# A change to a kernel

A Trainium2 kernel in raw Bass. Each change is traced through the code before it is run; then its result is given, and at the end why.

## The inputs

From the reference program:

~~~python
D_MODEL = 1024
BATCH = 1
SEQ = 512
DEPTH = 2
CTX_LEN = 256
GRID_W = 64
DEEPNORM_ALPHA = (2.0 * DEPTH) ** 0.25
DEEPNORM_BETA = (8.0 * DEPTH) ** -0.25
LN_EPS = 1e-6
SSD_HEAD_DIM = 64
D_SSD = D_MODEL
SSD_HEADS = D_SSD // SSD_HEAD_DIM
SSD_GROUPS = 4
SSD_HPG = SSD_HEADS // SSD_GROUPS
SSD_STATE = 128
SSD_CHUNK = 128
CONV_W = 5
CONV_CH = D_SSD + 2 * SSD_GROUPS * SSD_STATE
POOL_GROUPS = 4
POOL_CH = D_MODEL // 8
POOL_WINDOWS = (2, 4, 8, 16)
POOL_OUT = D_MODEL // POOL_GROUPS
PEER_HEADS = 8
N_KEYS = 128
N_EXPERTS = N_KEYS * N_KEYS
PEER_TOPK = 16
PEER_QDIM = 256
D_HALF = PEER_QDIM // 2
PEER_BLOCK = 128
COL_B = D_SSD
COL_C = COL_B + SSD_GROUPS * SSD_STATE
COL_DTF = COL_C + SSD_GROUPS * SSD_STATE
COL_DTB = COL_DTF + SSD_HEADS
SCAN_COLS = COL_DTB + SSD_HEADS
COL_Z = SCAN_COLS
COL_POOL = COL_Z + D_SSD
COL_GP = COL_POOL + POOL_GROUPS * POOL_CH
COL_GS = COL_GP + D_MODEL
W_IN_COLS = COL_GS + D_MODEL
~~~

The reference program's inputs, by name, type and shape:

~~~text
x: float32 [1, 512, 1024]
c: float32 [1, 1024]
ctx: float32 [1, 256, 1024]
c_ctx: float32 [1024]
w_mod: float32 [2, 1024, 6144]
b_mod: float32 [2, 6144]
w_in: float32 [2, 1024, 5664]
conv_w: float32 [2, 5, 2048]
conv_b: float32 [2, 2048]
a_log: float32 [2, 2, 16]
dt_bias: float32 [2, 2, 16]
d_skip: float32 [2, 16]
ssd_norm_g: float32 [2, 1024]
w_ssd_out: float32 [2, 1024, 1024]
pool_w: float32 [2, 4, 128, 256]
pool_scale: float32 [2, 1024]
w_o: float32 [2, 1024, 1024]
ln_g: float32 [2, 2, 1024]
ln_b: float32 [2, 2, 1024]
w_q: float32 [2, 1024, 2048]
sub_keys: float32 [2, 8, 2, 128, 128]
u_tab: float32 [2, 16384, 1024]
v_tab: float32 [2, 16384, 1024]
~~~

## The kernel

This version passes the check below. Parts that the changes do not touch are left out, as marked.

~~~python
from contextlib import ExitStack
import numpy as np
import concourse.bass as bass
from concourse import mybir
F32 = mybir.dt.float32
U32 = mybir.dt.uint32
F32R = mybir.dt.float32r
ALU = mybir.AluOpType
ACT = mybir.ActivationFunctionType
AX_X = mybir.AxisListType.X
LATENT, CONTEXT = 0, 1
P = 128
D = 1024
KT = D // P
DEPTH = 2
SEQ, CTX_LEN, GRID_W = 512, 256, 64
ALPHA = (2.0 * DEPTH) ** 0.25
EPS = 1e-6
HEADS, HEAD_DIM, GROUPS = 16, 64, 4
HPG = HEADS // GROUPS
GW = HPG * HEAD_DIM
CONV_W = 5
SCAN_TILES = 16
X_TILES, B_TILES = 8, 4
POOL_WINDOWS = (2, 4, 8, 16)
PEER_HEADS, N_KEYS, TOPK = 8, 128, 16
# ... lines 27 to 30 left out
WIDE = 256
PC_CONV, PC_BIAS, PC_SCALE, PC_NORM, PC_N = 0, 80, 96, 104, 112
# ... lines 33 to 36 left out
WIDE_SLOTS = 3
# ... lines 38 to 42 left out
RING = 8
NJ = 2
QUAD = P // NJ
RANKS = 16 // NJ
PAD = 8
NEG = -3.0e38
A_HT, A_XTOK, A_BT, A_CT, A_BTOK, A_ZS, A_HIN, A_SCR, A_ROWS = 0, 4096, 8192, 10240, 12288, 14336, 18432, 24576, 32000
A_TMP = A_HIN + 4096
# ... lines 51 to 55 left out
HALF = SEQ // 2
class Bag:
    pass
class Signal:
    def __init__(self, k, name):
        self.sem = k.ctx.enter_context(k.nc.semaphore(name))
        self.base = 0
    def at(self, n):
        return self.base + n
    def advance(self, n):
        self.base += n
def setup(nc, ctx, io):
    k = Bag()
    k.nc, k.ctx, k.io, k.wide_plan, k.wide_next = nc, ctx, io, [], 0
    k.used_up = 0
    k.free, k.place, k.sig, k.pre = SBUF_FREE, {}, {}, {}
# ... lines 72 to 82 left out
    k.gates = alias("pooled_gates", [P, 8, SEQ], "wide_high", dt=F32)
    k.rows = alias("norm_rows", [P, 2, D], "wide_high", NJ * D, dt=F32)
    k.ident = sb("identity", [P, P])
# ... lines 86 to 92 left out
    k.hfin = sb("final_states", [P, 2, D])
    k.arena = sb("arena", [P, ARENA])
# ... lines 95 to 101 left out
    k.ps = ctx.enter_context(nc.psum_tensor("banks", [P, 8, BANK], F32))
# ... lines 103 to 106 left out
    k.mod_used = Signal(k, "mod_used")
# ... lines 108 to 111 left out
    k.mod_parts = Signal(k, "mod_parts")
# ... lines 113 to 128 left out
    k.turn_copied = Signal(k, "turn_copied")
# ... lines 130 to 134 left out
    k.dt_vec = Signal(k, "dt_vec")
    k.dt_act = Signal(k, "dt_act")
    k.cum_ready = Signal(k, "cum_ready")
    k.xs_ready = Signal(k, "xs_ready")
    k.state_ready = Signal(k, "state_ready")
    k.state_added = Signal(k, "state_added")
# ... lines 141 to 157 left out
    k.mixed_ready = Signal(k, "mixed_ready")
    k.gp_proj = Signal(k, "gp_proj")
    k.gp_sig = Signal(k, "gp_sig")
    k.yp_proj = Signal(k, "yp_proj")
# ... lines 162 to 175 left out
    for name in ("top_ready", "soft_done", "picked", "matched", "chosen", "spread", "idx_ready", "gate_copied",
                 "masks_ready", "dots", "lhs_ready", "slot_free", "acc_ready", "acc_read", "copy_proj", "copy_ready"):
        k.sig[name] = Signal(k, name)
    (k.top_ready, k.soft_done, k.picked, k.matched, k.chosen, k.spread, k.idx_ready, k.gate_copied, k.masks_ready,
     k.dots, k.lhs_ready, k.slot_free, k.acc_ready, k.acc_read, k.copy_proj, k.copy_ready) = k.sig.values()
    k.stored = Signal(k, "stored")
    k.decay_ready = Signal(k, "decay_ready")
    k.cum_turned = Signal(k, "cum_turned")
    k.cum_moved = Signal(k, "cum_moved")
    k.cum_kept = Signal(k, "cum_kept")
    k.sums_landed = [Signal(k, f"sums_landed{i}") for i in range(4)]
    k.dt_parts = Signal(k, "dt_parts")
    k.dt_moved = Signal(k, "dt_moved")
    for name in ("turn", "h", "proj", "evac", "pad", "conv", "out"):
        k.pre[name] = Signal(k, "pre_" + name)
# ... lines 191 to 196 stand in the diff
    k.half_h = Signal(k, "half_h")
    k.half_proj = Signal(k, "half_proj")
    k.half_out = Signal(k, "half_out")
    k.half_kept = [Signal(k, f"half_kept{i}") for i in range(2)]
    k.pooled = Signal(k, "pooled")
    k.part_ready = Signal(k, "part_ready")
    k.part_kept = [Signal(k, f"part_kept{i}") for i in range(2)]
    k.wide_landed = [Signal(k, f"wide_landed{i}") for i in range(WIDE_SLOTS)]
# ... lines 205 to 207 left out
    out, at = [], 0
# ... lines 209 to 213 left out
def bc(ap, shape):
    return ap.unsqueeze(2).to_broadcast(shape)
def load_wides(k, sp, upto):
    upto = min(upto, len(k.wide_plan))
    while k.wide_next < upto:
        n = k.wide_next
        layer, block = k.wide_plan[n]
        if n >= WIDE_SLOTS:
            sp.wait_ge(k.wide_used.sem, n - WIDE_SLOTS + 1)
        sp.dma_start(k.wide[:, n % WIDE_SLOTS].rearrange("p t c -> p (t c)"),
                     k.io["wide"][layer, block]).then_inc(k.wide_landed[n % WIDE_SLOTS].sem, 16)
        k.wide_next += 1
def round_wides(k, act, last):
    while k.next_round <= last:
        n = k.next_round
        act.wait_ge(k.wide_landed[n % WIDE_SLOTS].sem, 16 * (n // WIDE_SLOTS + 1))
# ... lines 230 to 235 left out
def cut_wides(k, engine, last, unit=None):
# ... lines 237 to 253 left out
def finish_used(k, pe):
    if k.used_up:
        pe.drain().then_inc(k.wide_used.sem, k.used_up)
        k.used_up = 0
def keep_busy(k, bank, count):
    for _ in range(count):
        k.nc.tensor.matmul(k.ps[:, bank, 0:P], k.ident[:], k.ident[:], start=True, stop=True)
# ... lines 261 to 271 left out
        last = nc.tensor.matmul(out, ll, rh, start=False, stop=(kt == KT - 1))
# ... lines 273 to 281 left out
def modulate(k, act, v, T, at=0):
# ... lines 283 to 293 left out
def modulate_rest(k, dve, v, low, T, at=0):
# ... lines 295 to 306 left out
def stage_mods(k):
    nc, io = k.nc, k.io
# ... lines 309 to 312 left out
    mods = more_mods(k, 0, 0, brow, parts, 0, 1, n_blk)
    with nc.Block() as block:
        @block.sync
        def _(sp):
# ... lines 317 to 331 left out
        def _(act):
# ... lines 333 to 338 left out
        def _(pool):
# ... lines 340 to 343 left out
        def _(pe):
# ... lines 345 to 355 left out
def more_mods(k, layer, first, rows, parts, w0, rounds, per, alone=False):
    nc, io = k.nc, k.io
    ready0, used0, bias0, kept0 = k.mod_ready.base, k.mod_used.base, k.mod_bias.base, k.mod_kept.base
    parts0, moved0 = k.mod_parts.base, k.mod_moved.base
    parts = parts.rearrange("p (a c) -> p a c", a=2)
    span, count = per * WIDE, rounds * per
    bank = (lambda i: 7) if alone else (lambda i: 6 + i % 2)
    def load(sp, r):
        cut = slice(first * WIDE + r * span, first * WIDE + (r + 1) * span)
        if r:
            sp.wait_ge(k.mod_kept.sem, kept0 + 16 * r)
        sp.dma_start(rows[0:1, 0:span], io["b_mod"][0:1, layer, cut]).then_inc(k.mod_bias.sem, 16)
    def keep(sp, r):
        cut = slice(first * WIDE + r * span, first * WIDE + (r + 1) * span)
        sp.wait_ge(k.mod_used.sem, used0 + (r + 1) * per)
        sp.dma_start(io["mods"][layer, :, cut], rows[0:2, 0:span]).then_inc(k.mod_kept.sem, 16)
    def multiply(pe, i):
        if i < count:
            n = w0 + i
            pe.wait_ge(k.wide_landed[n % WIDE_SLOTS].sem, 16 * (n // WIDE_SLOTS + 1))
            if i >= 2 and not alone:
                pe.wait_ge(k.mod_used.sem, used0 + i - 1)
            for kt in range(KT):
                q = kt % 4
                last = nc.tensor.matmul(k.ps[32 * q:32 * q + 32, bank(i), 0:WIDE], k.csil[:, kt],
                                        k.wide[:, n % WIDE_SLOTS, kt], start=(kt < 4), stop=(kt >= 4))
                signal_used(k, last)
            last.then_inc(k.mod_parts.sem, 1)
            k.used_up += 1
        if i >= 1 and not alone:
            combine(pe, i - 1)
# ... lines 387 to 396 left out
    def take(act, i):
        move(act, i)
        if i >= 1:
            copy_out(act, i - 1)
# ... lines 401 to 413 left out
    m.load, m.keep, m.multiply, m.take, m.done, m.count = load, keep, multiply, take, done, count
# ... lines 415 to 423 left out
    (_, xtok, BT, CT, Btok, zs, hin, scr, pcols, hrow, wdt, modc, dts) = carve(
        k, 8 * 512, 4 * D, 4 * 512, 4 * 512, 4 * 512, 4 * D, 6 * D, A_ROWS - A_SCR, PC_N, HR_N, KT * 32, 16, 4 * 288)
    r = lambda ap, n: ap.rearrange("p (a b) -> p a b", a=n)
    v.xtok, v.BT, v.CT, v.Btok, v.zs = (r(xtok, 4), r(BT, 4), r(CT, 4), r(Btok, 4), r(zs, 4))
    v.hraw = r(k.arena[:, A_TMP:A_TMP + 2 * SEQ], 2)
    v.hin = hin.rearrange("p (d c e) -> p d c e", d=2, c=3)
    v.pcols, v.hrow, v.wdt, v.modc = pcols, hrow, r(wdt, KT), r(modc, 2)
    v.scr = scr
    v.raw_hin = hin
    v.dt, v.dta, v.e32, v.eac, v.dte, v.tmp32 = (r(dts[:, i * 128:(i + 1) * 128], 4) for i in range(6))
    v.cum = r(dts[:, 768:768 + 256], 4)
    v.ctot = r(dts[:, 1024:1024 + 128], 4)
# ... lines 436 to 439 left out
def stage_project(k, layer, stream, w0, full, kept=0):
    nc, io = k.nc, k.io
    T = SEQ if stream == 0 else CTX_LEN
    NT, tb = T // P, (2 if stream == 0 else 0)
# ... lines 444 to 448 left out
    mods = io["mods"][layer, stream]
# ... lines 450 to 456 left out
    decay = decay_steps(k, v, NT, 4)
# ... lines 458 to 463 left out
    with nc.Block() as block:
        @block.sync
        def _(sp):
            sp.dma_start(v.modc, mods[0:2 * D].rearrange("(a t p) -> p a t", a=2, p=P),
                         allow_slow_non_contiguous=True).then_inc(k.cols_loaded.sem, 16)
            sp.dma_start(v.pcols, io["pcols"][layer]).then_inc(k.loaded.sem, 16)
# ... lines 470 to 484 left out
        def _(pe):
            turn_tokens(k, pe, NT, tb)
            def turn(m):
                src = sx_or_bt(m)
# ... lines 489 to 535 left out
        def _(act):
# ... lines 537 to 584 left out
        def _(dve):
# ... lines 586 to 635 left out
def decay_steps(k, v, NT, bank):
# ... lines 637 to 651 left out
    def steps(dve):
        dve.wait_ge(k.dt_act.sem, act0 + 1)
        nc.vector.scalar_tensor_tensor(dt, dt, 0.0, v.tmp32[:, nt], ALU.max, ALU.add)
        dve.drain()
        ea = v.hrow[:, HR_ALOG:HR_ALOG + 32].unsqueeze(1).to_broadcast([P, NT, 32])
        nc.vector.scalar_tensor_tensor(v.dta[:, nt], dt, -1.0, ea, ALU.mult, ALU.mult).then_inc(k.dt_vec.sem, 1)
    def sums(pe):
        pe.wait_ge(k.dt_vec.sem, vec0 + 2)
        for t in range(NT):
            for d in range(2):
                nc.tensor.matmul(k.ps[:, bank, t * 64 + d * 16:t * 64 + d * 16 + 16], k.tri[:, d],
                                 v.dta[:, t, d * 16:d * 16 + 16], start=True, stop=True)
            last = nc.tensor.matmul(k.ps[:, bank, t * 64 + 32:t * 64 + 64], k.ones[:], v.dta[:, t],
                                    start=True, stop=True)
        last.then_inc(k.cum_ready.sem, 1)
    def rests(dve):
        dve.wait_ge(k.cum_ready.sem, cum0 + 1)
        nc.vector.tensor_copy(v.cum[:, nt], k.ps[:, bank, 0:NT * 64].rearrange("p (t c) -> p t c", c=64))
        dve.drain()
        nc.vector.tensor_tensor(v.e32[:, nt], v.cum[:, nt, 32:64], v.cum[:, nt, 0:32], ALU.subtract) \
            .then_inc(k.dt_vec.sem, 1)
# ... lines 673 to 677 left out
    def weights(dve):
        dve.wait_ge(k.dt_act.sem, act0 + 2)
        nc.vector.tensor_tensor(v.dte[:, nt], v.tmp32[:, nt], dt, ALU.mult)
    s = Bag()
    s.biased, s.logs, s.steps, s.sums, s.rests, s.decays, s.weights = biased, logs, steps, sums, rests, decays, weights
# ... lines 683 to 686 left out
def stage_states(k, layer, stream, w0=None, rows=True, mod_layer=0, first=0, count=0):
    nc, io = k.nc, k.io
    T = SEQ if stream == 0 else CTX_LEN
    NT = T // P
    v = mixer_views(k)
    xs = v.scr[:, 0:2 * D].rearrange("p (a b) -> p a b", a=2)
    hsum = v.scr[:, 2 * D:3 * D]
    ctx = stream == 1
    cum_rows = v.scr[0:32, 3 * D + 512:3 * D + 512 + T].rearrange("p (t c) -> p t c", t=NT)
    kept0 = k.cum_kept.base
    steps = [(d, t, o) for d in range(2)
             for o, t in enumerate(range(NT) if d == 0 else reversed(range(NT)))
             if ctx or o < NT - 1]
    mods = more_mods(k, mod_layer, first, k.gates[:].rearrange("p a c -> p (a c)"), v.scr[:, 3 * D:3 * D + 512], w0, 1, count) if count else None
    each = 3 if ctx else 1
    row0 = [x.base for x in k.sums_landed]
    with nc.Block() as block:
        @block.sync
        def _(sp):
            if mods:
                mods.load(sp, 0)
            if rows:
                sp.wait_ge(k.cum_moved.sem, k.cum_moved.at(1))
                sp.dma_start(io["cum"].rearrange("t r c -> r t c")[:, 0:NT], cum_rows).then_inc(k.cum_kept.sem, 16)
            if mods:
                load_wides(k, sp, w0 + 2 + WIDE_SLOTS)
            if rows:
                sp.wait_ge(k.cum_kept.sem, kept0 + 16)
# ... lines 715 to 720 left out
        def _(dve):
            heads = lambda ap: ap.rearrange("p (h e) -> p h e", h=HEADS)
            def scale_x(n):
                d, t, _ = steps[n]
                if n >= 2:
                    dve.wait_ge(k.state_ready.sem, k.state_ready.at(n - 1))
                nc.vector.tensor_tensor(heads(xs[:, n % 2]), heads(v.xtok[:, t]),
                                        bc(v.dte[:, t, d * 16:d * 16 + 16], [P, HEADS, HEAD_DIM]), ALU.mult) \
                    .then_inc(k.xs_ready.sem, 1)
            scale_x(0)
            for n, (d, t, o) in enumerate(steps):
# ... lines 732 to 735 left out
                src = (k.hfin[:, d] if not ctx else None) if o == 0 else v.hin[:, d, o - 1]
# ... lines 737 to 740 left out
                dve.wait_ge(k.state_ready.sem, k.state_ready.at(n + 1))
                st = k.ps[:, 2 + 2 * (n % 2):4 + 2 * (n % 2)].rearrange("p a b -> p (a b)")
# ... lines 743 to 746 left out
                last.then_inc(k.state_added.sem, 1)
                dve.drain()
        @block.scalar
        def _(act):
            if rows:
                act.wait_ge(k.cum_turned.sem, k.cum_turned.at(1))
                nc.scalar.copy(cum_rows, k.ps[0:32, 0, 0:T].rearrange("p (t c) -> p t c", t=NT)).then_inc(k.cum_moved.sem, 1)
# ... lines 754 to 762 left out
        def _(pe):
            if rows:
                for t in range(NT):
                    last = nc.tensor.transpose(k.ps[0:32, 0, t * P:(t + 1) * P], v.cum[:, t, 0:32], k.ident[:])
                last.then_inc(k.cum_turned.sem, 1)
            for i in range(2 if mods else 0):
                mods.multiply(pe, i)
            for n, (d, t, o) in enumerate(steps):
                pe.wait_ge(k.xs_ready.sem, k.xs_ready.at(n + 1))
                if n >= 2:
                    pe.wait_ge(k.state_added.sem, k.state_added.at(n - 1))
# ... lines 774 to 777 left out
                last.then_inc(k.state_ready.sem, 1)
                for i in range(2 + each * n, 2 + each * (n + 1) if n < len(steps) - 1 else mods.count + 1) if mods else ():
                    mods.multiply(pe, i)
            if rows and mods:
                pe.wait_ge(k.mod_used.sem, k.mod_used.at(-1))
# ... lines 783 to 797 left out
def load_sums(k, sp, v, n, t, d, g):
    h0 = d * 16 + g * HPG
    sp.dma_start(sum_rows(v)[:, n % 4].rearrange("p h c -> p (h c)"),
                 k.io["cum"][t, h0:h0 + HPG].rearrange("h c -> (h c)").unsqueeze(0).to_broadcast([P, HPG * P])) \
        .then_inc(k.sums_landed[n % 4].sem, 16)
def unit_decays(k, act, v, n, t, d, g, row0):
    act.wait_ge(k.sums_landed[n % 4].sem, row0[n % 4] + 16 * (n // 4 + 1))
    tile = decay_tiles(v)[n % 4]
    for h in range(HPG):
        col = d * 16 + g * HPG + h
        last = k.nc.scalar.activation(tile[:, h], sum_rows(v)[:, n % 4, h], ACT.Relu, bias=v.cum[:, t, col:col + 1],
                                      scale=-1.0)
    last.then_inc(k.seg_ready.sem, 1)
    act.drain()
    k.nc.scalar.activation(tile, tile, ACT.Exp, scale=-1.0).then_inc(k.decay_ready.sem, 1)
def products_bc(k, v, t, bank):
    for gg in range(GROUPS):
# ... lines 815 to 821 stand in the diff
    ctx = stream == 1
    v = mixer_views(k)
    s = v.scr
    cbm = s[:, 0:1024].rearrange("p (d c) -> p d c", d=2)
    cum_rows, m_buf = sum_rows(v), decay_tiles(v)
    xd = k.arena[:, A_HT:A_HT + 4 * D].rearrange("p (a d c) -> p a d c", a=2, d=2)
    ysum = s[:, 1024:1024 + D]
    ytmp = s[:, 2048:2048 + D]
    sq = s[:, 7168:7168 + 256]
    ss = v.e32[:, :, 0:GROUPS]
    heads = lambda ap: ap.rearrange("p (h e) -> p h e", h=HEADS)
    units = [(t, d, g) for t in range(NT) for d in range(2) for g in range(GROUPS)]
# ... lines 834 to 837 left out
    row0 = [x.base for x in k.sums_landed]
    gates = k.gates[:].rearrange("p a c -> p (a c)")
    mods = more_mods(k, mod_layer, first, gates[:, 4096 - count * WIDE:4096], k.arena[:, A_BTOK:A_BTOK + 512],
                     w0, 1, count, alone=True)
    turns = {4 * i: i for i in range(count)}
    turns[len(units) - 1] = count
    with nc.Block() as block:
        @block.gpsimd
        def _(pool):
            def scale_x(t):
                if t >= 2:
                    pool.wait_ge(k.y_ready.sem, k.y_ready.at(t - 1))
                for dd in range(2):
                    pool.tensor_tensor(heads(xd[:, t % 2, dd]), heads(v.xtok[:, t]),
                                       bc(v.dt[:, t, dd * 16:dd * 16 + 16], [P, HEADS, HEAD_DIM]), ALU.mult) \
                        .then_inc(k.xd_ready.sem, 1)
# ... lines 854 to 856 left out
        def _(sp):
# ... lines 858 to 868 left out
        def _(pe):
            def intra(n):
# ... lines 871 to 881 left out
                last.then_inc(k.y_ready.sem if g == GROUPS - 1 and d == 1 else k.group_summed.sem, 1)
# ... lines 883 to 912 left out
        def _(act):
# ... lines 914 to 939 left out
        def _(dve):
# ... lines 941 to 945 left out
            def mask(t, d):
                if d == 0:
                    dve.wait_ge(k.cb_ready.sem, k.cb_ready.at(t + 1))
                last = nc.vector.tensor_tensor(cbm[:, d].rearrange("p (g c) -> p g c", g=GROUPS),
                                               k.ps[:, CB].rearrange("p (g c) -> p g c", g=GROUPS),
                                               k.tri[:, d].unsqueeze(1).to_broadcast([P, GROUPS, P]), ALU.mult)
# ... lines 952 to 954 left out
            def add_inter(t, d):
                if (t, d) in inters:
                    i = inters.index((t, d))
                    dve.wait_ge(k.inter_ready.sem, k.inter_ready.at(i + 1))
                    dve.drain()
                    nc.vector.tensor_tensor(heads(ytmp), heads(k.ps[:, INT:INT + 2].rearrange("p a b -> p (a b)")),
                                            bc(v.eac[:, t, d * 16:d * 16 + 16], [P, HEADS, HEAD_DIM]), ALU.mult) \
                        .then_inc(k.inter_read.sem, 1)
# ... lines 963 to 968 stand in the diff
            for n, (t, d, g) in enumerate(units):
                if (d, g) == (0, 1) and t >= 1:
                    add_y(t - 1)
                dve.wait_ge(k.decay_ready.sem, k.decay_ready.at(n + 1))
                nc.vector.tensor_tensor(m_buf[n % 4], m_buf[n % 4],
                                        cbm[:, d, g * P:(g + 1) * P].unsqueeze(1).to_broadcast([P, HPG, P]),
                                        ALU.mult).then_inc(k.m_ready.sem, 1)
# ... lines 976 to 1032 left out
def stage_merge(k, layer, stream, w0, kept=0):
    nc, io = k.nc, k.io
    T = SEQ if stream == 0 else CTX_LEN
    NT, tb = T // P, (2 if stream == 0 else 0)
    grid = stream == 0
    ROWS, COLS = (SEQ // GRID_W, GRID_W) if grid else (1, CTX_LEN)
# ... lines 1039 to 1041 left out
    pool_w = s[:, 0:1024].rearrange("p (g c) -> p g c", g=4)
    icnt = s[:, 1024:1024 + 2048].rearrange("p (g c) -> p g c", g=4)[:, :, 0:T]
    sig = s[:, 3072:3072 + 1024].rearrange("p (a b) -> p a b", a=2)
# ... lines 1045 to 1050 left out
    SW = COLS + 2 * PAD
    pa = k.arena[:, 8192:8192 + ROWS * SW].rearrange("p (r c) -> p r c", r=ROWS)
    pb = k.arena[:, 8192 + 640:8192 + 640 + ROWS * SW].rearrange("p (r c) -> p r c", r=ROWS)
    pc = k.arena[:, 8192 + 1280:8192 + 1280 + ROWS * SW].rearrange("p (r c) -> p r c", r=ROWS)
    ra = k.arena[:, 10240:10240 + 1536].rearrange("p (r c) -> p r c", r=24)
    rb = k.arena[:, 12288:12288 + 1536].rearrange("p (r c) -> p r c", r=24)
    rc = s[:, 5120:5120 + 1536].rearrange("p (r c) -> p r c", r=24)
    tmp = k.arena[:, 12288 + 1536:12288 + 2048]
    sgs = k.arena[:, A_HIN:A_HIN + 4096].rearrange("p (m c) -> p m c", m=8)
    merged = k.arena[:, A_BT:A_BT + 4096].rearrange("p (m c) -> p m c", m=8)
    mixed = k.arena[:, A_TMP:A_TMP + 2048].rearrange("p (g c) -> p g c", g=4)
# ... lines 1062 to 1070 left out
    mods = io["mods"][layer, stream]
    with nc.Block() as block:
        @block.sync
        def _(sp):
            if kept:
                for g in range(4):
                    sp.dma_start(mixed[:, g, 0:kept], io["pre_pool"][g, :, 0:kept]).then_inc(k.reloaded[0].sem, 16)
            sp.dma_start(pool_w, io["pool_w"][layer]).then_inc(k.loaded.sem, 16)
            ic = (io["icnt_grid"] if grid else io["icnt_line"])
            sp.dma_start(icnt, ic.unsqueeze(0).to_broadcast([P, 4, T])).then_inc(k.loaded.sem, 16)
# ... lines 1081 to 1083 left out
            if kept:
                for m in range(8):
                    sp.dma_start(sgs[:, m, 0:kept], io["pre_gs"][m, :, 0:kept]).then_inc(k.reloaded[1].sem, 16)
                for m in range(8):
                    sp.dma_start(gp_kept[:, m], io["pre_gp"][m, :, 0:kept]).then_inc(k.reloaded[2].sem, 16)
            load_wides(k, sp, w0 + 10 + WIDE_SLOTS)
            sp.wait_ge(k.merged0.sem, k.merged0.at(8))
            for dst, src in ((lng, io["ln_g"][layer, 0]), (lnb, io["ln_b"][layer, 0])):
                sp.dma_start(dst, src.unsqueeze(0).to_broadcast([P, D])).then_inc(k.loaded.sem, 16)
# ... lines 1093 to 1095 left out
        def _(pe):
# ... lines 1097 to 1161 left out
        def _(act):
# ... lines 1163 to 1182 left out
            for m in range(8):
# ... lines 1184 to 1189 left out
                if kept and m == 3:
                    act.wait_ge(k.reloaded[1].sem, S0 + 128)
# ... lines 1192 to 1194 left out
            for m in range(8):
# ... lines 1196 to 1200 left out
                if kept:
                    if m == 0:
                        act.wait_ge(k.reloaded[2].sem, G0 + 128)
# ... lines 1204 to 1206 left out
            for kt in range(KT):
                act.wait_ge(k.yt_turned.sem, k.yt_turned.at(kt + 1))
                nc.scalar.activation(k.act_a[:, kt, 0:T], k.ps[:, YT[kt % 4], 0:T], ACT.Copy,
                                     scale=v.pcols[:, PC_NORM + kt:PC_NORM + kt + 1]).then_inc(k.y_hi.sem, 1)
            for m in range(8):
# ... lines 1212 to 1214 left out
                nc.scalar.copy(k.act_c[:, m, 0:T], merged[:, m, 0:T]).then_inc(k.merged_hi.sem, 1)
# ... lines 1216 to 1219 left out
        def _(pool):
            cut_wides(k, pool, w0 + n_wide - 1)
        @block.vector
        def _(dve):
# ... lines 1224 to 1230 left out
            if kept:
                dve.wait_ge(k.reloaded[0].sem, P0 + 64)
# ... lines 1233 to 1237 left out
            for m in range(8):
                dve.wait_ge(k.yp_proj.sem, k.yp_proj.at(m + 1))
# ... lines 1240 to 1247 left out
                if 1 <= m <= NT:
                    y = v.zs[:, m - 1].rearrange("p (g c) -> p g c", g=GROUPS)
                    nc.vector.tensor_tensor(y, y, bc(rinv[:, m - 1], [P, GROUPS, GW]), ALU.mult).then_inc(k.yn_ready.sem, 1)
# ... lines 1251 to 1272 left out
            for n, (q, t) in enumerate(output_order(NT)):
# ... lines 1274 to 1276 left out
                nc.vector.tensor_tensor(tmp[:, 0:WIDE], k.ps[:, n % 4, 0:WIDE], g1row[:, quarter], ALU.mult).then_inc(k.mix_read.sem, 1)
# ... lines 1278 to 1291 left out
    for x in (k.gp_proj, k.gp_sig, k.yp_proj, k.merged0, k.gs_proj, k.gs_sig, k.ys_proj, k.merged1,
# ... lines 1293 to 1297 left out
    for x in (k.var_ready, k.std_ready):
        x.advance(n_now)
    return w0 + n_wide
def reload_views(k):
    v, e = mixer_views(k), Bag()
    e.mixed = v.scr[:, 2048:4096].rearrange("p (g c) -> p g c", g=4)
    e.icnt = v.scr[:, 4096:6144].rearrange("p (g c) -> p g c", g=4)
# ... lines 1305 to 1360 stand in the diff
                if m == X_TILES:
                    pe.wait_ge(k.reloaded[1].sem, B + 16 * B_TILES)
                src = tiles[:, m] if m < X_TILES else v.BT[:, m - X_TILES]
                if m >= 4:
                    pe.wait_ge(k.turn_copied.sem, k.turn_copied.at(m - 3))
# ... lines 1366 to 1377 stand in the diff
            for m in range(X_TILES + B_TILES):
                act.wait_ge(k.turned.sem, k.turned.at(m + 1))
# ... lines 1380 to 1413 stand in the diff
    for x in (k.turned, k.turn_copied):
        x.advance(X_TILES + B_TILES)
# ... lines 1416 to 1421 stand in the diff
    padded = across[0]
    dve.drain()
    nc.vector.tensor_copy(padded[:, :, PAD:PAD + COLS], rows(plane))
    dve.drain()
    def widen(bufs, count, axis_cut):
        src, w, step = bufs[0], 2, 0
        while True:
            extra = (win - w) // 2
            lo, n = PAD - extra, count + 2 * extra
            left, right = (1, 0) if w == 2 else (w // 4, w // 4)
            dst = bufs[1 + step % 2]
            nc.vector.tensor_tensor(axis_cut(dst, lo, lo + n), axis_cut(src, lo - left, lo - left + n),
                                    axis_cut(src, lo + right, lo + right + n), ALU.add)
            dve.drain()
            if w == win:
                return dst
            src, w, step = dst, 2 * w, step + 1
    box = widen(across, COLS, lambda ap, a, b: ap[:, :, a:b])[:, :, PAD:PAD + COLS]
    if down:
        nc.vector.tensor_copy(down[0][:, PAD:PAD + ROWS], box)
        dve.drain()
        box = widen(down, ROWS, lambda ap, a, b: ap[:, a:b])[:, PAD:PAD + ROWS]
    nc.vector.tensor_tensor(rows(tmp), box, rows(icnt), ALU.mult)
    dve.drain()
    nc.vector.tensor_tensor(plane, tmp, plane, ALU.subtract).then_inc(k.mixed_ready.sem, 1)
def stage_finish(k, layer, w0):
    nc, io = k.nc, k.io
    T, NT, tb = SEQ, SEQ // P, 2
# ... lines 1450 to 1458 left out
    tmp = s[:, 0:512]
# ... lines 1460 to 1465 left out
    mods = io["mods"][layer, LATENT]
    P0, G0 = k.reloaded[0].base, k.reloaded[1].base
    with nc.Block() as block:
        @block.sync
        def _(sp):
            for m in range(8):
                sp.dma_start(merged[:, m], io["pre_part"][m]).then_inc(k.reloaded[0].sem, 16)
            for m in range(8):
                sp.dma_start(sgs[:, m], io["pre_gs"][m]).then_inc(k.reloaded[1].sem, 16)
            for dst, src in ((g1row, mods[2 * D:3 * D]), (lng, io["ln_g"][layer, 0]), (lnb, io["ln_b"][layer, 0])):
                sp.dma_start(dst, src.unsqueeze(0).to_broadcast([P, D])).then_inc(k.loaded.sem, 16)
# ... lines 1477 to 1481 left out
        def _(pe):
# ... lines 1483 to 1515 left out
        def _(act):
            nc.scalar.activation(rms[:, 0:NT], v.e32[:, 0:NT, 0:GROUPS], ACT.Sqrt, bias=k.eps[:],
                                 scale=1.0 / GW).then_inc(k.rms_ready.sem, 1)
            round_wides(k, act, w0)
            for kt in range(KT):
                act.wait_ge(k.yt_turned.sem, k.yt_turned.at(kt + 1))
                nc.scalar.activation(k.act_a[:, kt, 0:T], k.ps[:, YT[kt % 4], 0:T], ACT.Copy,
                                     scale=v.pcols[:, PC_NORM + kt:PC_NORM + kt + 1]).then_inc(k.y_hi.sem, 1)
            round_wides(k, act, w0 + 1)
            for m in range(8):
# ... lines 1526 to 1528 left out
                nc.scalar.copy(k.act_c[:, m, 0:T], merged[:, m, 0:T]).then_inc(k.merged_hi.sem, 1)
# ... lines 1530 to 1533 left out
        def _(pool):
# ... lines 1535 to 1537 left out
        def _(dve):
# ... lines 1539 to 1541 left out
            for t in range(NT):
                y = v.zs[:, t].rearrange("p (g c) -> p g c", g=GROUPS)
                nc.vector.tensor_tensor(y, y, bc(rinv[:, t], [P, GROUPS, GW]), ALU.mult).then_inc(k.yn_ready.sem, 1)
# ... lines 1545 to 1592 left out
def peer_views(k, NT):
    v = Bag()
    ring, h2T, scores, lhs, small, spare, pre = carve(k, RING * 2 * D, NT * D, NT * 2048, 8 * QUAD, 2536, D,
# ... lines 1596 to 1610 left out
        v.pcols = pre[:, 7200:7200 + 96]
# ... lines 1612 to 1618 left out
        v.pcols = pre[:, 592:688]
# ... lines 1620 to 1627 left out
    b.Btok, b.xs, b.xtok = rows(2048, 1024), rows(3072, 512), rows(4096, 2048)
    b.e32, b.tmp32, b.dta, b.dte, b.ctot = (rows(3584 + 64 * i, 64) for i in range(5))
    b.cum, b.eac = rows(3584 + 320, 128), b.dta
    b.dt, b.hrow = v.stage.rearrange("p a (t c) -> p (a t) c", t=2), v.pcols[:, 0:HR_N]
    return b
def chooser(k, layer, v):
    nc = k.nc
    at = [0]
# ... lines 1636 to 1640 left out
    spare, cand = small(256), small(256)
# ... lines 1642 to 1737 left out
def weave(*threads):
    heads = [[next(g, None), n, g] for n, g in enumerate(threads)]
    while True:
# ... lines 1741 to 1743 left out
        first = min(live, key=lambda h: (h[0], h[1]))
        first[0] = next(first[2], None)
def stage_peer(k, layer, stream, w0, last_stage, ahead=False):
    nc, io = k.nc, k.io
    T = SEQ if stream == 0 else CTX_LEN
    NT, tb = T // P, (2 if stream == 0 else 0)
# ... lines 1750 to 1754 left out
    mods = io["mods"][layer, stream]
# ... lines 1756 to 1764 left out
    AN = AT // P
# ... lines 1766 to 1783 left out
    kept0 = [x.base for x in k.pre_kept]
# ... lines 1785 to 1794 left out
    if back:
        b = back_views(v)
        decay = decay_steps(k, b, AN, 6)
# ... lines 1798 to 1804 left out
    with nc.Block() as block:
        @block.sync
        def _(sp):
# ... lines 1808 to 1811 left out
                sp.dma_start(v.pcols, io["pcols"][ahead_layer, :, 0:96]).then_inc(k.cols_loaded.sem, 16)
# ... lines 1813 to 1820 left out
            if ahead:
                for e in range(ITEMS):
# ... lines 1823 to 1825 left out
                    if e == 0:
                        dst, src = io["pre_dt"][:, 0:AN * 32], v.stage[:, 0, 0:AN * 32]
# ... lines 1828 to 2176 left out
        def _(pe):
# ... lines 2178 to 2297 left out
            def halves():
# ... lines 2299 to 2308 left out
                for e in range(HALF_ITEMS):
# ... lines 2310 to 2318 left out
                    for kt in range(KT):
                        if kt and kt % 2 == 0:
                            yield half_at(e) + kt
                        out, part = k.ps[:, 6, 0:HALF], slice(e % 2 * P, (e % 2 + 1) * P)
# ... lines 2323 to 2331 left out
            def states():
# ... lines 2333 to 2346 left out
                for r, (d, g) in enumerate(rounds):
                    yield round_at(r) + 3.0
                    pe.wait_ge(k.xs_ready.sem, k.xs_ready.at(r + 1))
                    if r == 0:
                        pe.wait_ge(k.turn_copied.sem, k.turn_copied.at(BACK_M))
                    if r >= 2:
                        pe.wait_ge(k.state_added.sem, k.state_added.at(r - 1))
# ... lines 2354 to 2356 left out
                    last.then_inc(k.state_ready.sem, 1)
# ... lines 2358 to 2377 left out
            def retrieve():
# ... lines 2379 to 2381 left out
                for u in range(UNITS):
                    t = u // PEER_HEADS
                    a = 2 * (t % 2)
                    first, final = u % PEER_HEADS == 0, u % PEER_HEADS == PEER_HEADS - 1
# ... lines 2386 to 2421 left out
        for name, count in (("turn", KT), ("h", KT), ("proj", ITEMS), ("evac", ITEMS), ("pad", 1), ("conv", PRE_SCAN),
                            ("out", ITEMS)):
# ... lines 2424 to 2452 left out
def build(nc, io):
    with ExitStack() as ctx:
        k = setup(nc, ctx, io)
        plan = k.wide_plan
        blocks = lambda layer, *spans: [(layer, b) for a, z in spans for b in range(a, z)]
        queries = (W_Q, W_MOD)
        mixer = ((W_SCAN, W_POOL), (W_POOL, W_GP), (W_GS, W_SSD), (W_GP, W_GS), (W_SSD, W_Q))
        early, late = (W_MOD, W_MOD + 8), (W_MOD + 8, N_WIDE)
        plan += blocks(0, early, *mixer[:1], late, *mixer[1:], queries, (W_SCAN, W_SSD))
        plan += blocks(1, early, (W_MOD + 8, W_MOD + 16)) + blocks(0, (W_SSD, W_Q), queries)
        plan += blocks(1, (W_SCAN, W_SCAN + PRE_BLOCKS[4]), (W_Z, W_POOL), *mixer[1:4], *mixer[:1], (W_MOD + 16, N_WIDE), *mixer[1:], queries)
        w = stage_mods(k)
        w = stage_project(k, 0, CONTEXT, w, True)
        w = stage_states(k, 0, CONTEXT, w, mod_layer=0, first=8, count=12)
# ... lines 2467 to 2475 stand in the diff
        stage_states(k, 1, LATENT)
        w = stage_outputs(k, LATENT, False, w, 1, 16, 8)
        w = stage_merge(k, 1, LATENT, w, HALF)
        stage_peer(k, 1, LATENT, w, True)
def wide_blocks(w):
    n = w.shape[1] // WIDE
    return w.reshape(KT, P, n, WIDE).transpose(2, 1, 0, 3).reshape(n, P, KT * WIDE)
def inverse_counts(length, win):
    t = np.arange(length)
    lo, hi = np.maximum(t - win // 2, 0), np.minimum(t + win - 1 - win // 2, length - 1)
    return (1.0 / (hi - lo + 1)).astype(np.float32)
def kernel(x, c, ctx, c_ctx, w_mod, b_mod, w_in, conv_w, conv_b, a_log, dt_bias, d_skip,
# ... lines 2488 to 2525 left out
    io = {}
    for name, a in arrays.items():
        arrays[name] = np.ascontiguousarray(a)
        io[name] = nc.dram_tensor(f"in_{name}", a.shape, F32, kind="ExternalInput").ap()
    io["mods"] = nc.dram_tensor("mod_rows", (DEPTH, 2, 6 * D), F32, kind="Internal").ap()
    for name, tiles in (("pre_scan", SCAN_TILES), ("pre_z", 8), ("pre_pool", 4), ("pre_gp", 8), ("pre_gs", 8), ("pre_part", 8)):
        io[name] = nc.dram_tensor(name, (tiles, P, SEQ), F32, kind="Internal").ap()
    io["cum"] = nc.dram_tensor("cum_rows", (4, 32, P), F32, kind="Internal").ap()
    io["pre_dt"] = nc.dram_tensor("pre_dt", (P, P), F32, kind="Internal").ap()
# ... lines 2535 to 2538 left out
~~~

## The check

Each version is built for the chip and then run in the instruction-level simulator with its race detector on. The run must end, and the outputs must be finite and agree with the reference within bounds. A version can fail by a data race, a semaphore race, a deadlock, NaN or inf, wrong values, a read of memory that it has not written, or a refusal by the build. The simulator fills memory that was never written with NaN and refuses most reads of bytes that still belong to an earlier tile.

## Change 1, to the kernel above

~~~diff
--- before.py
+++ after.py
@@ -191,6 +191,7 @@
     k.pre_kept = [Signal(k, f"pre_kept{i}") for i in range(4)]
     k.reloaded = [Signal(k, f"reloaded{i}") for i in range(4)]
     k.early_in = Signal(k, "early_in")
+    k.z_back = Signal(k, "z_back")
     k.back_in = Signal(k, "back_in")
     k.back_landed = [Signal(k, f"back_landed{i}") for i in range(2)]
     k.half_turned = Signal(k, "half_turned")
@@ -815,7 +816,7 @@
         last = k.nc.tensor.matmul(k.ps[:, bank, gg * P:(gg + 1) * P], v.BT[:, gg, t * P:(t + 1) * P],
                                   v.CT[:, gg, t * P:(t + 1) * P], start=True, stop=True)
     last.then_inc(k.cb_ready.sem, 1)
-def stage_outputs(k, stream, squares_here, w0, mod_layer, first, count):
+def stage_outputs(k, stream, squares_here, w0, mod_layer, first, count, z_landed=0):
     nc, io = k.nc, k.io
     T = SEQ if stream == 0 else CTX_LEN
     NT = T // P
@@ -963,6 +964,8 @@
                     dve.drain()
                     nc.vector.tensor_tensor(ysum, ysum, ytmp, ALU.add)
             def gate(t):
+                if z_landed and t == 0:
+                    dve.wait_ge(k.z_back.sem, z_landed)
                 dve.drain()
                 nc.vector.tensor_tensor(v.zs[:, t], v.zs[:, t], ysum, ALU.mult).then_inc(k.gated.sem, 1)
             mask(0, 0)
@@ -1305,56 +1308,108 @@
     e.pool_w = v.scr[:, 6144:7168].rearrange("p (g c) -> p g c", g=4)
     e.hrow, e.dt, e.pcols = v.hrow, v.dt, v.pcols
     return e
-def stage_reload(k, layer):
+def stage_reload_states(k, layer, w0, mod_layer, first, count):
     nc, io = k.nc, k.io
     NT, ROWS, COLS = SEQ // P, SEQ // GRID_W, GRID_W
     v = mixer_views(k)
     tiles = k.arena[:, A_HT:A_HT + 4096].rearrange("p (m c) -> p m c", m=X_TILES)
+    xs = k.arena[:, A_HT:A_HT + 2 * D].rearrange("p (a b) -> p a b", a=2)
+    hsum = k.arena[:, A_HT + 2 * D:A_HT + 3 * D]
+    mod_parts = k.arena[:, A_HT + 3 * D:A_HT + 3 * D + 512]
+    cum_rows = k.arena[0:32, A_HT + 3 * D + 512:A_HT + 4 * D].rearrange("p (t c) -> p t c", t=NT)
     early = reload_views(k)
     mixed, icnt, pool_w = early.mixed, early.icnt, early.pool_w
     SW = COLS + 2 * PAD
-    pa = v.raw_hin[:, 0:ROWS * SW].rearrange("p (r c) -> p r c", r=ROWS)
-    pb = v.raw_hin[:, 640:640 + ROWS * SW].rearrange("p (r c) -> p r c", r=ROWS)
-    ra = v.raw_hin[:, 1280:1280 + 1536].rearrange("p (r c) -> p r c", r=24)
-    rb = v.raw_hin[:, 2816:2816 + 1536].rearrange("p (r c) -> p r c", r=24)
+    spare = k.gates[:].rearrange("p a c -> p (a c)")
+    sig = spare[:, 0:1024].rearrange("p (a c) -> p a c", a=2)
+    mod_rows = spare[:, 1024:2048]
+    pa, pb, pc = (spare[:, at:at + ROWS * SW].rearrange("p (r c) -> p r c", r=ROWS) for at in (2048, 2688, 3328))
+    zs = k.arena[:, A_ZS:A_ZS + 4096]
+    ra, rb = (zs[:, at:at + 1536].rearrange("p (r c) -> p r c", r=24) for at in (0, 1536))
+    part = zs[:, 3072:4096].rearrange("p (a c) -> p a c", a=2)
     tmp = v.scr[:, 0:512]
-    pc = v.raw_hin[:, 4352:4352 + ROWS * SW].rearrange("p (r c) -> p r c", r=ROWS)
     rc = v.scr[:, 512:512 + 1536].rearrange("p (r c) -> p r c", r=24)
-    part = v.raw_hin[:, 5120:6144].rearrange("p (a c) -> p a c", a=2)
-    sig = k.gates
-    decay = decay_steps(k, v, NT, 6)
-    X, B, C, Z = (k.reloaded[i].base for i in range(4))
+    decay = decay_steps(k, v, NT, 4)
+    X, B, C, G = (x.base for x in k.reloaded)
+    kept0, rests_done = k.cum_kept.base, k.dt_vec.base
+    row0 = [x.base for x in k.sums_landed]
+    steps = [(d, t, o) for d in range(2) for o, t in enumerate(range(NT) if d == 0 else reversed(range(NT)))
+             if o < NT - 1]
+    heads = lambda ap: ap.rearrange("p (h e) -> p h e", h=HEADS)
+    mods = more_mods(k, mod_layer, first, mod_rows, mod_parts, w0, 2, count // 2)
     with nc.Block() as block:
         @block.sync
         def _(sp):
+            def gate_rows(m):
+                sp.dma_start(sig[:, m % 2], io["pre_gp"][m]).then_inc(k.reloaded[3].sem, 16)
+            def store(m):
+                sp.wait_ge(k.part_ready.sem, k.part_ready.at(m + 1))
+                sp.dma_start(io["pre_part"][m], part[:, m % 2]).then_inc(k.part_kept[m % 2].sem, 16)
+            def wides(i):
+                load_wides(k, sp, w0 + i + WIDE_SLOTS)
+            def z_rows(pair):
+                for b in range(4):
+                    sp.dma_start(v.zs[:, 2 * pair:2 * pair + 2, b * WIDE:(b + 1) * WIDE],
+                                 io["pre_z"][2 * b + pair].rearrange("p (t c) -> p t c", t=2)).then_inc(k.z_back.sem, 16)
             for m in range(X_TILES):
                 sp.dma_start(tiles[:, m], io["pre_scan"][m]).then_inc(k.reloaded[0].sem, 16)
             for m in range(B_TILES):
                 sp.dma_start(v.BT[:, m], io["pre_scan"][X_TILES + m]).then_inc(k.reloaded[1].sem, 16)
-            for m in range(8):
-                sp.dma_start(sig[:, m], io["pre_gp"][m]).then_inc(k.reloaded[3].sem, 16)
+            gate_rows(0)
+            gate_rows(1)
             for m in range(B_TILES):
                 sp.dma_start(v.CT[:, m], io["pre_scan"][X_TILES + B_TILES + m]).then_inc(k.reloaded[2].sem, 16)
-            for b in range(4):
-                for pair in range(2):
-                    sp.dma_start(v.zs[:, 2 * pair:2 * pair + 2, b * WIDE:(b + 1) * WIDE],
-                                 io["pre_z"][2 * b + pair].rearrange("p (t c) -> p t c", t=2)).then_inc(k.reloaded[2].sem, 16)
-            def store(m):
-                sp.wait_ge(k.part_ready.sem, k.part_ready.at(m + 1))
-                sp.dma_start(io["pre_part"][m], part[:, m % 2]).then_inc(k.part_kept[m % 2].sem, 16)
-            for m in range(8):
-                store(m)
-            sp.wait_ge(k.reloaded[2].sem, C + 16 * (B_TILES + 8))
+            mods.load(sp, 0)
+            wides(1)
+            sp.wait_ge(k.cum_moved.sem, k.cum_moved.at(1))
+            sp.dma_start(io["cum"].rearrange("t r c -> r t c")[:, 0:NT], cum_rows).then_inc(k.cum_kept.sem, 16)
+            store(0)
+            store(1)
+            gate_rows(2)
+            gate_rows(3)
+            wides(2)
+            store(2)
+            store(3)
+            gate_rows(4)
+            gate_rows(5)
+            sp.wait_ge(k.cum_kept.sem, kept0 + 16)
+            sp.wait_ge(k.mixed_ready.sem, k.mixed_ready.at(4))
+            for n in range(4):
+                load_sums(k, sp, v, n, 0, 0, n)
+            wides(3)
+            store(4)
+            store(5)
+            gate_rows(6)
+            gate_rows(7)
+            z_rows(0)
+            wides(4)
+            store(6)
+            store(7)
+            mods.keep(sp, 0)
+            mods.load(sp, 1)
             for i in range(2):
                 sp.wait_ge(k.part_kept[i].sem, k.part_kept[i].at(64))
+            z_rows(1)
+            wides(count)
+            mods.keep(sp, 1)
         @block.tensor
         def _(pe):
             def mix(m):
                 pe.wait_ge(k.mixed_ready.sem, k.mixed_ready.at(m // 2 + 1))
                 if m >= 2:
                     pe.wait_ge(k.part_ready.sem, k.part_ready.at(m - 1))
-                nc.tensor.matmul(k.ps[:, 4 + m % 2], pool_w[:, m // 2, (m % 2) * P:(m % 2 + 1) * P],
+                nc.tensor.matmul(k.ps[:, m % 2], pool_w[:, m // 2, (m % 2) * P:(m % 2 + 1) * P],
                                  mixed[:, m // 2], start=True, stop=True).then_inc(k.yp_proj.sem, 1)
+            def state(n):
+                d, t, _ = steps[n]
+                pe.wait_ge(k.xs_ready.sem, k.xs_ready.at(n + 1))
+                if n >= 2:
+                    pe.wait_ge(k.state_added.sem, k.state_added.at(n - 1))
+                for g in range(GROUPS):
+                    last = nc.tensor.matmul(k.ps[:, 2 + 2 * (n % 2) + g // 2, (g % 2) * GW:(g % 2 + 1) * GW],
+                                            v.Btok[:, t, g * P:(g + 1) * P], xs[:, n % 2, g * GW:(g + 1) * GW],
+                                            start=True, stop=True)
+                last.then_inc(k.state_ready.sem, 1)
             for m in range(X_TILES + B_TILES):
                 if m == 0:
                     pe.wait_ge(k.reloaded[0].sem, X + 16 * X_TILES)
@@ -1366,12 +1421,40 @@
                 for t in range(NT):
                     last = nc.tensor.transpose(k.ps[:, m % 4, t * P:(t + 1) * P], src[:, t * P:(t + 1) * P], k.ident[:])
                 last.then_inc(k.turned.sem, 1)
-            for g in range(4):
-                if g == 0:
-                    decay.sums(pe)
-                mix(2 * g)
-                mix(2 * g + 1)
-            keep_busy(k, 7, 8)
+            decay.sums(pe)
+            mods.multiply(pe, 0)
+            pe.wait_ge(k.turn_copied.sem, k.turn_copied.at(X_TILES + B_TILES))
+            mix(0)
+            mix(1)
+            pe.wait_ge(k.dt_vec.sem, rests_done)
+            for t in range(NT):
+                last = nc.tensor.transpose(k.ps[0:32, 5, t * P:(t + 1) * P], v.cum[:, t, 0:32], k.ident[:])
+            last.then_inc(k.cum_turned.sem, 1)
+            mix(2)
+            mix(3)
+            mods.multiply(pe, 1)
+            state(0)
+            mix(4)
+            mix(5)
+            mods.multiply(pe, 2)
+            pe.wait_ge(k.cum_moved.sem, k.cum_moved.at(1))
+            state(1)
+            mix(6)
+            mix(7)
+            mods.multiply(pe, 3)
+            state(2)
+            mods.multiply(pe, 4)
+            state(3)
+            mods.multiply(pe, 5)
+            state(4)
+            mods.multiply(pe, 6)
+            state(5)
+            mods.multiply(pe, 7)
+            mods.multiply(pe, 8)
+            pe.wait_ge(k.mod_used.sem, k.mod_used.at(-1))
+            pe.wait_ge(k.reloaded[2].sem, C + 16 * B_TILES)
+            products_bc(k, v, 0, 6)
+            finish_used(k, pe)
         @block.scalar
         def _(act):
             decay.logs(act)
@@ -1380,34 +1463,72 @@
                 dst = (v.xtok[:, :, m * P:(m + 1) * P] if m < X_TILES
                        else v.Btok[:, :, (m - X_TILES) * P:(m - X_TILES + 1) * P])
                 nc.scalar.copy(dst, k.ps[:, m % 4].rearrange("p (t c) -> p t c", c=P)).then_inc(k.turn_copied.sem, 1)
+            mods.take(act, 0)
             decay.decays(act)
+            act.wait_ge(k.cum_turned.sem, k.cum_turned.at(1))
+            nc.scalar.copy(cum_rows, k.ps[0:32, 5, 0:SEQ].rearrange("p (t c) -> p t c", t=NT)).then_inc(k.cum_moved.sem, 1)
+            for i in range(1, count + 1):
+                mods.take(act, i)
+                if i == 4:
+                    act.wait_ge(k.yp_proj.sem, k.yp_proj.at(8))
+                    unit_decays(k, act, v, 0, 0, 0, 0, row0)
+                if i == 5:
+                    unit_decays(k, act, v, 1, 0, 0, 1, row0)
         @block.vector
         def _(dve):
             nc.vector.memset(pa, 0.0)
             nc.vector.memset(ra, 0.0)
             def join(m):
-                if m == 0:
-                    dve.wait_ge(k.reloaded[3].sem, Z + 128)
+                dve.wait_ge(k.reloaded[3].sem, G + 32 * (m // 2 + 1))
                 dve.wait_ge(k.yp_proj.sem, k.yp_proj.at(m + 1))
                 if m >= 2:
                     dve.wait_ge(k.part_kept[m % 2].sem, k.part_kept[m % 2].at(16 * (m // 2)))
-                nc.vector.scalar_tensor_tensor(part[:, m % 2], k.ps[:, 4 + m % 2], v.pcols[:, PC_SCALE + m:PC_SCALE + m + 1],
-                                               sig[:, m], ALU.mult, ALU.mult).then_inc(k.part_ready.sem, 1)
+                nc.vector.scalar_tensor_tensor(part[:, m % 2], k.ps[:, m % 2], v.pcols[:, PC_SCALE + m:PC_SCALE + m + 1],
+                                               sig[:, m % 2], ALU.mult, ALU.mult).then_inc(k.part_ready.sem, 1)
+            def box(g):
+                box_means(k, dve, mixed[:, g], POOL_WINDOWS[g], ROWS, COLS, (pa, pb, pc), (ra, rb, rc), icnt[:, g], tmp)
+            def scale_x(n):
+                d, t, _ = steps[n]
+                if n >= 2:
+                    dve.wait_ge(k.state_ready.sem, k.state_ready.at(n - 1))
+                nc.vector.tensor_tensor(heads(xs[:, n % 2]), heads(v.xtok[:, t]),
+                                        bc(v.dte[:, t, d * 16:d * 16 + 16], [P, HEADS, HEAD_DIM]), ALU.mult) \
+                    .then_inc(k.xs_ready.sem, 1)
+            def state(n):
+                d, t, o = steps[n]
+                if n + 1 < len(steps):
+                    scale_x(n + 1)
+                src = k.hfin[:, d] if o == 0 else v.hin[:, d, o - 1]
+                nc.vector.tensor_tensor(heads(hsum), heads(src),
+                                        bc(v.ctot[:, t, d * 16:d * 16 + 16], [P, HEADS, HEAD_DIM]), ALU.mult)
+                dve.drain()
+                dve.wait_ge(k.state_ready.sem, k.state_ready.at(n + 1))
+                st = k.ps[:, 2 + 2 * (n % 2):4 + 2 * (n % 2)].rearrange("p a b -> p (a b)")
+                nc.vector.tensor_tensor(v.hin[:, d, o], hsum, st, ALU.add).then_inc(k.state_added.sem, 1)
+                dve.drain()
             decay.biased(dve)
-            for g, win in enumerate(POOL_WINDOWS):
-                if g == 2:
-                    decay.rests(dve)
-                if g == 3:
-                    decay.weights(dve)
-                box_means(k, dve, mixed[:, g], win, ROWS, COLS, (pa, pb, pc), (ra, rb, rc), icnt[:, g], tmp)
-                if g == 0:
-                    decay.steps(dve)
-                if g >= 1:
-                    join(2 * g - 2)
-                    join(2 * g - 1)
+            box(0)
+            decay.steps(dve)
+            box(1)
+            box(2)
+            decay.rests(dve)
+            join(0)
+            join(1)
+            box(3)
+            decay.weights(dve)
+            join(2)
+            join(3)
+            dve.wait_ge(k.turn_copied.sem, k.turn_copied.at(X_TILES))
+            scale_x(0)
+            state(0)
+            join(4)
+            join(5)
+            state(1)
             join(6)
             join(7)
-    for x, n in zip(k.reloaded, (X_TILES, B_TILES, B_TILES + 8, 8)):
+            for n in range(2, len(steps)):
+                state(n)
+    for x, n in zip(k.reloaded, (X_TILES, B_TILES, B_TILES, 8)):
         x.advance(16 * n)
     for x in k.part_kept:
         x.advance(64)
@@ -1416,6 +1537,13 @@
     k.mixed_ready.advance(4)
     for x in (k.yp_proj, k.part_ready):
         x.advance(8)
+    for x in (k.xs_ready, k.state_ready, k.state_added):
+        x.advance(len(steps))
+    k.cum_turned.advance(1)
+    k.cum_moved.advance(1)
+    k.cum_kept.advance(16)
+    k.z_back.advance(128)
+    return w0 + count
 def box_means(k, dve, plane, win, ROWS, COLS, across, down, icnt, tmp):
     nc = k.nc
     rows = lambda ap: ap.rearrange("p (r c) -> p r c", r=ROWS)
@@ -2467,9 +2595,8 @@
         w = stage_outputs(k, CONTEXT, False, w, 0, 20, 4)
         w = stage_merge(k, 0, CONTEXT, w)
         w = stage_peer(k, 0, CONTEXT, w, False, ahead=True)
-        stage_reload(k, 0)
-        w = stage_states(k, 0, LATENT, w, mod_layer=1, first=0, count=8)
-        w = stage_outputs(k, LATENT, True, w, 1, 8, 8)
+        w = stage_reload_states(k, 0, w, 1, 0, 8)
+        w = stage_outputs(k, LATENT, True, w, 1, 8, 8, k.z_back.base)
         w = stage_finish(k, 0, w)
         w = stage_peer(k, 0, LATENT, w, False, ahead=True)
         w = stage_project(k, 1, LATENT, w, True, HALF)
~~~

### Trace

1. The diff, hunk by hunk.
 - `setup`: new semaphore `z_back`.
 - `stage_outputs`: new argument `z_landed`; `gate(0)` waits on `z_back`.
 - `stage_reload` and the layer-0 latent `stage_states` become one block, `stage_reload_states`. In `arena`, `xs`, `hsum`, `mod_parts` and `cum_rows` lie over the reloaded tiles (0:4096). `sig`, `mod_rows`, `pa`, `pb`, `pc` lie in `gates`. `ra`, `rb`, `part` lie in the `zs` bytes.
 - PSUM: mixes in banks 0 and 1, states in 2 to 5, decay sums in 4, cum turn in 5, mods in 6 and 7.
 - SP, PE, ACT and DVE programs are interleaved anew; `keep_busy` goes.
 - Tail: advances for `xs_ready`, `state_ready`, `state_added`, the cum signals and `z_back`. `build` passes `k.z_back.base`.

2. Extents. In `gates`, `sig` is 0:1024, `mod_rows` 1024:2048 (span 4*256 = 1024), `pa` 2048:2688, `pb` to 3328, `pc` to 3968, inside 4096. In `zs`, `ra` is 0:1536, `rb` 1536:3072, `part` 3072:4096. In the tiles, `xs` is 0:2048, `hsum` 2048:3072, parts 3072:3584, `cum_rows` 3584:4096. Nothing overlaps inside a region.

3. Are tiles overwritten while PE still transposes them? ACT's `take(0)` follows its twelfth turn copy, which waits `turned` 12. DVE waits `turn_copied.at(X_TILES)` before `scale_x(0)`, and that covers tiles 0 to 7 and the `xtok` bytes it reads. Closed.

4. Do `z_rows` hit live bytes? `z_rows(0)` writes 0:2048, over `ra` and part of `rb`. SP has waited `mixed_ready.at(4)`, whose increment sits on the last instruction of `box(3)`. `z_rows(1)` writes 2048:4096 after both `part_kept` reach 64, four stores of 16 each. The tail advances `z_back` by 128 = 8 DMAs of 16, and `gate(0)` waits for that full value before reading `zs`. Closed.

5. The `sig` slots. `gate_rows(2)` follows `store(0)` and `store(1)`, so `part_ready` is 2 and joins 0 and 1 have read slots 0 and 1. `join(2)` waits G+64, the full count of four DMAs. `join(6)` waits G+128. No later DMA can fill an earlier wait, because it is issued only after the joins it would disturb. `join(6)` waits `part_kept[0]` 48, met by stores 0, 2, 4. Closed.

6. Is there a circular wait? `wides(1)` reaches block w0+3 and needs block w0 released, which the first matmul of `multiply(1)` would signal if `signal_used` posts `used_up`; its body is left out. `multiply(1)` stands behind `mix(3)`, which needs `part_ready` 2, and joins 0 and 1 need from SP only gate rows 0 and 1, issued earlier. `wides(2)` needs `multiply(2)`, behind `state(0)` and `mix(5)`: joins 2 and 3, whose gate rows precede `wides(2)`. `wides(3)` needs `multiply(3)`, behind `mix(7)`: `part_ready` 6, gate rows 4 and 5 already issued. `wides(4)` needs `state(2)`: `xs_ready` 3 from DVE `state(1)`, which waits only `state_ready` 2. The second bias load waits for `mod_used` 4, posted in `take(4)`, before `take(5)` would need it. The last wides need `finish_used`, which waits on nothing SP still owes. No cycle.

7. PSUM. Mixes in banks 0 and 1 follow the wait for all twelve turn copies, which also frees banks 2 and 3 for `state(0)`. `state(1)` takes banks 4 and 5: bank 4 was read by `rests`, covered by `rests_done`, and bank 5 by the cum copy, covered by `cum_moved`. `rests_done` is the base after `decay_steps`. The stage tail, visible in full, has no `dt_vec` advance, so it must happen inside that helper; three increments (biased, steps, rests) fit. `products_bc` in bank 6 waits `mod_used.at(-1)`, the release of item 6. Closed.

8. `load_sums` runs after `mixed_ready` 4, while mixes 4 to 7 may still read `mixed` and `pool_w`. The bodies of `sum_rows` and `decay_tiles` are left out. The old `stage_states` kept its parts and `cum_rows` in 3072:4096 of `scr`. A `sum_rows` equal to the `icnt` bytes 4096:6144 would fit the chosen waits, with ACT waiting `yp_proj` 8 for tiles over `pool_w`. This stays unproved either way.

9. Reads that a block boundary used to order. `hsum` reads `v.ctot`, written by ACT in `decays`, body left out. Even if `dt_act` fires before the `ctot` write, the cum copy follows on ACT, whose queue the Trainium skill (PSUM page) calls strict FIFO. SP waits `cum_moved` before gate rows 2 and 3, and `join(2)` waits for those. ACT to DVE is therefore covered. `v.cum` for the PE transposes is covered by `rests_done`.

10. The other moved read is `v.dte`. `weights` writes it on DVE: `nc.vector.tensor_tensor(v.dte[:, nt], v.tmp32[:, nt], dt, ALU.mult)`, with no increment and no drain. Formerly `box_means(3)` with its drains followed, and the reader was in the next block. Now the order is `decay.weights(dve)`, `join(2)`, `join(3)`, `wait_ge(turn_copied)`, `scale_x(0)`, and `scale_x(0)` reads `bc(v.dte[:, t, ...])`. `join` contains waits and one `scalar_tensor_tensor`, no drain.

11. Does some wait in between carry the completion of `weights`? `join(2)` waits G+64, whose DMAs follow `store(1)`, so `part_ready` 2, posted before `weights`. `yp_proj` 3 and 4 come from mixes 2 and 3, which need `part_ready` 1 and 2, also earlier. `part_kept` 16 belongs to stores 0 and 1. `turn_copied` 8 is ACT's copies. The first increment after `weights` is `join(2)`'s own `part_ready` 3, and nothing DVE waits for before `scale_x(0)` depends on it. No edge exists.

12. Does same-engine order suffice? The Trainium skill (VectorE page) says the automatic pipeline flush does not make a same-engine read-after-write safe. It also says one intervening DVE op removed the measured staleness, so the bytes may come out right with two joins between. A race detector that asks for a semaphore or an explicit drain still sees a write and a read with nothing between. The printed DVE code guards comparable dependences with `dve.drain()`: inside `steps`, `rests`, `widen`, `state` and `add_inter`. This pair lacks it.

13. Other DVE pairs: `hsum` to the add is drained, and so is `hin` to the next `state`. `memset(pa)` and `memset(ra)` meet the drain at the head of `box_means`. `dt` read by `weights` is drained by the boxes. Only `dte` is exposed.

14. Weighing: slots, banks, wait counts and progress hold as far as printed. The fault met first is the undrained `dte` write read by `scale_x(0)`, present on every schedule, and a data race if the detector tracks pipelined same-engine hazards. Second is the unseen placement of `sum_rows`, also a data race if wrong. The forecast is a data race, tempered by the two intervening joins.

Verdict before the run: it fails with a data race (chance of passing: 40 in 100).

### Result

The version failed with a data race.

~~~text
RaceCondition: Single-core race (core 0)
READ(arena_65) without proper synchronization with prior op WRITE(arena_65) which is DVE instruction #1381, but this READ is only synchronized with DVE instructions through #1379.
Prior Instruction I-10184 : DVE TensorTensor wait:S[dt_act]>=4 out=[dt.float32@arena_65_set+32976:[[33896, 128], [1, 128]]] in=[dt.float32@arena_65_set+33104:[[33896, 128], [1, 128]], dt.float32@arena_65_set+32464:[[33896, 128], [1, 128]]] op=AluOpType.mult 
Current Instruction I-10194 : DVE TensorTensor wait:S[turn_copied]>=20 out=[dt.float32@arena_65_set:[[33896, 128], [1, 1024]]] in=[dt.float32@arena_65_set+4096:[[33896, 128], [1, 1024]], dt.float32@arena_65_set+32976:[[33896, 128], [1, 16], [0, 64]]] op=AluOpType.mult  update:S[xs_ready]++1
~~~

## Trying a fix

Steps 10 to 12 found it. Prior instruction #1381 is the `weights` multiply into `v.dte`, waiting `dt_act` 4; the read at offset 32976 is `scale_x(0)`, waiting `turn_copied` 20. DVE is synchronized only through #1379. One drain before `scale_x(0)` supplies the edge for both joins' schedule.

~~~diff
--- before.py
+++ after.py
@@ -1520,4 +1520,5 @@
             join(3)
             dve.wait_ge(k.turn_copied.sem, k.turn_copied.at(X_TILES))
+            dve.drain()
             scale_x(0)
             state(0)
~~~

The drain stands after `weights` and before the first read of `v.dte`, so every later `scale_x` is covered too. It changes no semaphore count, no space and no wait order, so it adds no deadlock. What remains is a fault the first one hid: the placement of `sum_rows` and `decay_tiles`, the `ctot` write on ACT, or the last `mods.keep`, all resting on left-out lines. The printed waits fit them, so a pass is more likely than not. Chance of passing: 80 in 100.

The patched version passed the check.

The run confirms the cause of the try: with the drain the detector reports nothing, and no second fault shows. It was not run on a chip. The patch cures the fault, since `v.dte` is finished before `scale_x(0)` reads it. Where it stands it also makes `scale_x(0)` wait for both joins, whose results it does not read. A drain directly after `decay.weights(dve)` would also order the pair. The forecast's worries about `sum_rows`, `ctot` and `mods.keep` were guesses at left-out lines.

## Why change 1 failed

The rule, from the message and the Trainium skill's VectorE page, is that program order on DVE does not order a write before a later read. In the kernel before the change, `box_means` with its `dve.drain()` calls ran after `weights`, and the reader stood in the next block, `stage_states`. Merging the stages and moving `box(3)` ahead of `weights` removed both.

Harm on a chip stays unclear, as step 12 has it.

The trace in hindsight. The forecast before the first run was right. Steps 10 and 11 decided it; step 12 weighed the chip evidence fairly.

Step 6 is false where it says that `xs_ready` 3 comes from "DVE `state(1)`, which waits only `state_ready` 2". `state(1)` calls `scale_x(2)` first, which waits `state_ready.at(1)`; the wait for 2 follows that increment. The absence of a cycle stands.

The pass of the patched version settles, for the simulator, the doubt about `sum_rows` in step 8. Steps 6, 7 and 8 leaned on left-out bodies. Step 9 used ACT's strict FIFO queue for completion of the `ctot` write; the pass reports no race there, and the chip side is not run.

To carry over. When stages are merged or DVE steps reordered, list each DVE write that a later DVE instruction reads, and check that a drain, or a wait that depends on the write's completion, still stands between the two. An increment on the write orders nothing unless such a wait counts on it.
